# A change to a kernel

A Trainium2 kernel in raw Bass. Each change is traced through the code before it is run; then its result is given, and at the end why.

## The inputs

From the reference program:

~~~python
D_MODEL = 1024
BATCH = 1
SEQ = 2048
DEPTH = 1
ATT_HEADS = 8
ATT_KV_HEADS = 2
HEAD_DIM = 64
ATT_WIDTH = ATT_HEADS * HEAD_DIM
KV_WIDTH = ATT_KV_HEADS * HEAD_DIM
IDX_HEADS = 8
IDX_DIM = 64
TOPK_MAX = 256
Q_BLOCK = 128
ROPE_THETA = 500000.0
ROPE_FRACTION = 4
HG_HEADS = 4
HG_KDIM = 128
HG_VDIM = 128
HG_FWIDTH = HG_HEADS * HG_KDIM
HG_WIDTH = HG_HEADS * HG_VDIM
CHUNK = 64
MIX_WIDTH = ATT_WIDTH + HG_WIDTH
D_FF = ((-(-8 * D_MODEL // 3) + 255) // 256) * 256
NORM_EPS = 1e-6
IN_SPLITS = (ATT_WIDTH, KV_WIDTH, KV_WIDTH, IDX_HEADS * IDX_DIM, IDX_DIM, IDX_HEADS,
             HG_FWIDTH, HG_FWIDTH, HG_WIDTH, HG_WIDTH)
IN_WIDTH = sum(IN_SPLITS)
kernel_name = "hymba_dsa_hgrn2_sandwich_layer"
_drawn_inputs = setup_inputs
def setup_inputs(seed: int = 0) -> dict:
    key = jax.random.key(seed)
    ks = jax.random.split(key, 13)
    f32 = jnp.float32
    def w(k, shape, fan_in):
        return jax.random.normal(k, shape, f32) * (fan_in ** -0.5)
    def gain(k, shape):
        return 1.0 + 0.02 * jax.random.normal(k, shape, f32)
    return {
        "x": jax.random.normal(ks[0], (BATCH, SEQ, D_MODEL), f32),
        "norm_pre_mix": gain(ks[1], (DEPTH, D_MODEL)),
        "w_in": w(ks[2], (DEPTH, D_MODEL, IN_WIDTH), D_MODEL),
        "w_out": w(ks[3], (DEPTH, MIX_WIDTH, D_MODEL), MIX_WIDTH),
        "norm_post_mix": gain(ks[4], (DEPTH, D_MODEL)),
        "hg_lower_bound": jax.random.normal(ks[5], (DEPTH + 1, HG_FWIDTH), f32),
        "hg_out_norm": gain(ks[6], (DEPTH, HG_WIDTH)),
        "norm_pre_ffn": gain(ks[7], (DEPTH, D_MODEL)),
        "w_gate": w(ks[8], (DEPTH, D_MODEL, D_FF), D_MODEL),
        "w_up": w(ks[9], (DEPTH, D_MODEL, D_FF), D_MODEL),
        "w_down": w(ks[10], (DEPTH, D_FF, D_MODEL), D_FF),
        "norm_post_ffn": gain(ks[11], (DEPTH, D_MODEL)),
    }
def setup_inputs(seed=0):
    import zlib
    import numpy as np
    out = dict(_drawn_inputs(seed))
    spreads = {}
    factors = {'norm_post_mix': 3.496,
     'hg_out_norm': 3.459,
     'norm_pre_ffn': 3.443,
     'norm_post_ffn': 4.894}
    for name, (base, spread) in spreads.items():
        noise = np.random.default_rng([zlib.crc32(name.encode()), seed]).standard_normal(out[name].shape)
        drawn = base * np.exp(spread * noise) if base else spread * noise
        out[name] = __import__('jax').numpy.asarray(drawn.astype(out[name].dtype))
    for name, factor in factors.items():
        out[name] = (out[name] * factor).astype(out[name].dtype)
    return out
~~~

## The kernel

This version passes the check below. Parts that the changes do not touch are left out, as marked.

~~~python
from contextlib import ExitStack
import numpy as np
import concourse.bass as bass
from concourse import mybir
F32 = mybir.dt.float32
F32R = mybir.dt.float32r
BF16 = mybir.dt.bfloat16
ALU = mybir.AluOpType
ACT = mybir.ActivationFunctionType
AX_X = mybir.AxisListType.X
P = 128
T, D = 2048, 1024
NB = T // P
KD = D // P
HEADS, KV, HD = 8, 2, 64
# ... lines 16 to 20 left out
FF = 2816
NF = FF // P
# ... lines 23 to 27 left out
IN_W = sum(SPLITS)
# ... lines 29 to 31 left out
CW = 342
W_AT = [KD * sum(w for _, w in CHUNKS[:n]) for n in range(NC_IN)]
# ... lines 34 to 39 left out
SB = 512
NS = T // SB
TS = SB // P
def shape_constants():
# ... lines 44 to 48 left out
    for n, h in enumerate(LEVELS):
# ... lines 50 to 64 left out
        def sb(name, shape):
            return ctx.enter_context(nc.sbuf_tensor(name, shape, F32))
# ... lines 67 to 75 left out
def turned_rows(g, eng, link, kept, rt, b):
    eng.wait_ge(kept.row_in[b % 2], 16 * (b // 2 + 1))
    r = kept.row[:, b % 2, :]
    for c0, n_heads in ((Q0, HEADS + KV), (QI0, IH + 1)):
        x = r[:, c0:c0 + n_heads * HD].rearrange("p (h d) -> p h d", d=HD)
        x1, x2 = x[:, :, 0:ROPE], x[:, :, ROPE:2 * ROPE]
        cos = kept.rope[:, b, 0:1, :].broadcast_to([P, n_heads, ROPE])
        sin = kept.rope[:, b, 1:2, :].broadcast_to([P, n_heads, ROPE])
        for n, (xx, cs) in enumerate(((x1, cos), (x2, sin), (x2, cos), (x1, sin))):
# ... lines 85 to 88 left out
def project_hgrn_phase(nc, a, proj_d, mix_d, kept):
# ... lines 90 to 95 left out
    for n, (s, col) in enumerate(chunks):
# ... lines 97 to 104 left out
    for c in range(1, len(chunks)):
        if chunks[c][0] != chunks[c - 1][0]:
            for i, (load, norm) in enumerate(((-20, -11), (-18, -9), (-16, -7), (-4, -2))):
                e = len(tiles)
                tiles.append(4 * chunks[c][0] + i)
                turned_after[4 * c - 4 + i] = e
                normed_at[4 * c + norm] = e
                loaded_at.setdefault(4 * c + load, []).append(e)
                uses_tile[4 * c + i] = e
    NT = len(tiles)
    with ExitStack() as ctx:
        def sb(name, shape, dt=F32):
            return ctx.enter_context(nc.sbuf_tensor(name, shape, dt))
        def psum(name, shape):
            return ctx.enter_context(nc.psum_tensor(name, shape, F32))
        def sem(name):
            return ctx.enter_context(nc.semaphore("p_" + name))
        h_hi = sb("h_hi", [P, KD, 4 * P], F32R)
        h_lo = sb("h_lo", [P, KD, 4 * P], F32R)
        w_raw = sb("w_raw", [P, KD * CW])
        w_hi = sb("w_hi", [P, 2, KD * CW], F32R)
        w_lo = sb("w_lo", [P, 2, KD * CW], F32R)
        stage = sb("stage", [P, 2, 2, CW])
        xt = kept.xt
        gain = sb("gain_in", [P, D])
        ident = kept.ident
# ... lines 131 to 168 left out
        w_in = [sem("w_in0"), sem("w_in1")]
# ... lines 170 to 173 left out
        w_hi_ready, w_lo_ready = sem("w_hi_ready"), sem("w_lo_ready")
# ... lines 175 to 188 left out
        def enter(key, who):
            use[key] = len(reader)
            reader.append(who)
        def enter_turns(first, end):
            for n in range(first, end):
# ... lines 194 to 198 left out
        for b in range(NB):
            ends = [begin[b]] + [slot_end(b, k) for k in range(SLOTS)]
            for k, what in enumerate((("hqk", "tail"), ("decay0",), ("decay1",), ("level0",), ("decay2",),
# ... lines 202 to 233 left out
        def _(sp):
# ... lines 235 to 238 left out
            def load_w(c, u):
                if c >= 1:
                    sp.wait_ge(w_lo_ready, 2 * (c - 1) + u + 1)
                at, half = W_AT[chunks[c][1]], KD // 2 * width(c)
                sp.dma_start(w_raw[:, half_of(c, u)], a["w_in"][:, at + u * half:at + (u + 1) * half]).then_inc(w_in[u], 16)
            def store(n):
# ... lines 245 to 247 left out
                rows = proj_d[t * P:(t + 2) * P, c0:c0 + w].rearrange("(i p) e -> p i e", p=P)
                sp.dma_start(rows, stage[:, n // 2 % 2, :, 0:w]).then_inc(stored[n // 2 % 2], 16)
            def load_row(b):
# ... lines 251 to 254 left out
                sp.dma_start(row[:, b % 2, :], proj_d[b * P:(b + 1) * P, HQ0:IN_W]).then_inc(row_in[b % 2], 16)
# ... lines 256 to 272 left out
            for n in range(0, NPROD, 2):
                for e in loaded_at.get(n, []):
# ... lines 275 to 280 left out
                if n == 148:
                    wait_pair_full(sp, ("xT", NT - 1))
                    sp.dma_start(kept.causal[:], a["c_causal"]).then_inc(kept.const_in, 16)
                    sp.dma_start(kept.rope[:], a["c_rope"]).then_inc(kept.const_in, 16)
                    for b in range(2):
                        sp.dma_start(kept.row[:, b, 0:HQ0], proj_d[b * P:(b + 1) * P, 0:HQ0]).then_inc(kept.row_in[b], 16)
# ... lines 287 to 291 left out
        def _(pool):
# ... lines 293 to 300 left out
            def dense(first, end):
                for n in range(first, end):
# ... lines 303 to 321 left out
        def _(act):
# ... lines 323 to 334 left out
            def next_hi(c, u):
                act.wait_ge(w_in[u], 16 * (c + 1))
                e = half_of(c, u)
                s.activation(w_hi[:, c % 2, e], w_raw[:, e], ACT.Copy).then_inc(w_hi_ready, 1)
# ... lines 339 to 347 left out
            def dense(first, end):
                for n in range(first, end):
# ... lines 350 to 392 left out
            def store_mix(b):
                act.wait_ge(hg_half, b + 1)
                act.dma_start(mix_d[b * P:(b + 1) * P, ATT:D], mix[:]).then_inc(mix_stored, 16)
# ... lines 396 to 439 left out
        def _(dve):
# ... lines 441 to 451 left out
            def w_low(c, u):
                dve.wait_ge(w_hi_ready, 2 * c + u + 1)
                e = half_of(c, u)
                v.tensor_tensor(w_lo[:, c % 2, e], w_raw[:, e], w_hi[:, c % 2, e].bitcast(F32), ALU.subtract)\
                 .then_inc(w_lo_ready, 1)
            def dense(first, end):
                for n in range(first, end):
# ... lines 459 to 585 left out
            dve.wait_ge(kept.const_in, 2 * 16)
            scratch = decay[:].rearrange("p a m t -> p (a m t)")[:, 0:4 * (KV + HEADS) * ROPE]
            turned_rows(v, dve, link, kept, scratch.rearrange("p (n h d) -> p n h d", n=4, d=ROPE), 0)
# ... lines 589 to 591 left out
        def _(pe):
# ... lines 593 to 599 left out
            def product(n):
# ... lines 601 to 607 left out
                for k in range(KD):
                    if i == 0 and k % (KD // 2) == 0:
                        pe.wait_ge(w_lo_ready, 2 * c + k // (KD // 2) + 1)
                    at = k // (KD // 2) * KD // 2 * CW + k % (KD // 2) * w
                    e = slice(at, at + w)
                    t.matmul(out, h_hi[:, k, tok], w_hi[:, u, e], start=(k == 0), stop=False)
                    t.matmul(out, h_hi[:, k, tok], w_lo[:, u, e], start=False, stop=False)
                    last = t.matmul(out, h_lo[:, k, tok], w_hi[:, u, e], start=False, stop=(k == KD - 1))
                last.then_inc(tile_done, 1)
            def dense(first, end):
                for n in range(first, end):
# ... lines 619 to 682 left out
                levels(b, 0)
                carried(b, 0)
                dense(slot_end(b, 2), slot_end(b, 3))
                decays(b, 2)
                dense(slot_end(b, 3), slot_end(b, 4))
                levels(b, 1)
                carried(b, 1)
                dense(slot_end(b, 4), slot_end(b, 5))
                decays(b, 3)
                output(b, 0)
                dense(slot_end(b, 5), slot_end(b, 6))
                levels(b, 2)
                carried(b, 2)
                output(b, 1)
                dense(slot_end(b, 6), slot_end(b, 7))
                levels(b, 3)
                carried(b, 3)
                key_values(b)
                output(b, 2)
                dense(slot_end(b, 7), slot_end(b, 8))
            output(NB - 1, 3)
            dense(begin[NB], NPROD)
EARLY = tuple(range(1, NS)) + (0,)
LAST = NS - 1
# ... lines 707 to 714 stand in the diff
    FIRST_TWO = min(b for b in range(NB) if pairs_of(b) == 2)
    asked, answered = (1, 4, 7), (2, 5, 8)
    SEARCH = {(0, "A"): (0,), (0, "B"): (1,), (1, "A"): (2,), (2, "A"): (3,), (2, "B"): (4,), (3, "A"): (5,), (4, "A"): (6,),
              (4, "B"): (7,), (5, "A"): (8,), (6, "A"): (9,), (6, "B"): (10,), (7, "A"): (11,)}
    LATE_SEARCH = {(3, "B"): (0, 1), (4, "A"): (2,), (4, "B"): (3, 4), (5, "A"): (5,), (5, "B"): (6, 7),
                   (6, "A"): (8, 9), (6, "B"): (10,), (7, "A"): (11,)}
    def search(b, h, name):
        return (LATE_SEARCH if b and b % TS == 0 else SEARCH).get((h, name), ())
    def own_halvings(t):
        return (1, 0, 1, 0, 1, 1, 1, 0, 1) if NK(t) <= 2 * TOPK else (1, 1, 1, 0, 1, 1, 1, 1, 1)
    COUNTS = len(asked)
    items = []
    for s in EARLY:
        items += [("half", s, i) for i in range(TS)]
        items += [("part", s, 1, n, i) for n in range(2) for i in range(TS)]
    OUTS = [(n, i) for pair_of in range(0, TS, 2) for n in range(2) for i in (pair_of, pair_of + 1)]
    for s in range(NS):
        outs = [("out", s, 0, n, i) for n, i in OUTS]
        if s == 0:
            items += [("turn", 0, 0), ("turn", 0, 1)] + outs[:4]
            FIRST = len(items)
            items += [("turn", 0, 2), outs[4], ("turn", 0, 3)] + outs[5:]
        elif s < LAST:
            items += [outs[0], ("turn", s, 2), outs[1], ("turn", s, 3)] + outs[2:]
        else:
            items += [outs[0], ("turn", s, 2)] + outs[1:5] + [("turn", s, 3)] + outs[5:]
        first = [("up", s, 0, m, half, part) for part in range(2) for m in range(2) for half in range(2)]
        items += [("gap", s, 0), ("gap", s, 1)] + first[:3] + [("gap", s, 2), first[3], ("gap", s, 3)] + first[4:]
        made = 0
        for g, (f0, f1) in enumerate(GROUPS):
# ... lines 745 to 749 left out
            for n in range(2):
                for i in range(TS):
                    items.append(("down", s, g, n, i))
    at = {x: n for n, x in enumerate(items)}
# ... lines 754 to 758 left out
    for x in items:
        if x[0] in ("half", "turn", "gap"):
            h_order[x] = len(h_order)
        if x[0] != "gap":
            done_count[x] = len(done_count) + 1
            if bank_of(x) not in piece:
                piece[bank_of(x)] = len(pieces)
                pieces.append(bank_of(x))
    def added_later(s):
        return 0 < s < LAST
    def read_by(x):
        if x[0] == "part" or (x[0] == "out" and added_later(x[1])) or (x[0] == "down" and x[2] == 0):
            return "act"
        return "low" if x[0] in ("half", "turn") else "dve"
    read_count = {}
    for x in pieces:
        read_count[x] = 1 + (h_order[x] if read_by(x) == "low" else
                             sum(1 for y in pieces[:piece[x]] if read_by(y) == read_by(x)))
    units, unit_first, unit_last = [], [], []
    def units_of(x):
        if x[0] == "up":
            return [x[:5]]
        if x[0] == "part":
            return [("part", 0, x[2], x[3], j) for j in range(4)]
        if x[0] == "out":
            return [("out", x[1], x[2], x[3], j) for j in range(4)]
        f0, f1 = GROUPS[x[2]]
        return [("down", x[1], x[2], x[3], j) for j in range(f1 - f0)]
    unit_no = {}
    for n, x in enumerate(items):
        if x[0] in ("part", "out", "up", "down"):
            for u in units_of(x):
                if u not in unit_no:
                    unit_no[u] = len(units)
                    units.append(u)
# ... lines 794 to 799 stand in the diff
        loads_after.setdefault(freed, []).append(u)
# ... lines 801 to 809 stand in the diff
        weight[key] = w
    KEYS_1 = 2
    def openings(b, h):
        if b < 0:
            return [("keys", 0), ("q", 0)]
        if b == 0 and h == KEYS_1:
            return [("keys", 1)]
        if b + 1 < NB and h == HEADS - 1:
            return [("q", b + 1)]
        if b + 2 < NB and h == HEADS - 2:
            return [("qi", b + 2), ("keys", b + 2)]
        return []
    for b in range(NB):
        for c in range(pairs_of(b + 1) if 2 <= b + 1 < NB else 0):
            w = min(1024, NK(b + 1) - 1024 * c) / 1024
            for h in range(IH):
                slot(("i", b, c, h), 1.05 * w)
        slot(("s", b), 1.5)
        head = (23 * NK(b) / 1024 + 8) / HEADS
        for h in range(HEADS):
            shares = (0.4, 0.3, 0.3) if pairs_of(b) == 2 else (0.5, 0.5)
            if h == HEADS - 2 and b + 2 < NB:
                slot(("O", b, 0), 1.0)
            for name, share in zip("ABC", shares):
                slot((name, b, h), head * share)
# ... lines 835 to 837 left out
    for s in range(-1, NS - 1):
# ... lines 839 to 841 left out
        last = at["out", s + 1, 0, 0, 0] - 1
# ... lines 843 to 846 left out
        beside = sum(BESIDE.get(x, 0) for x in mine)
        each = (sum(weight[k] for k in window) - beside) / sum(x not in BESIDE for x in mine)
        so_far, spent = 0.0, 0.0
        for k in window:
            so_far += weight[k]
            first = done
            while done <= last and spent + BESIDE.get(items[done][0], each) <= so_far + 1e-6:
                spent += BESIDE.get(items[done][0], each)
                done += 1
            fills[k] = (first, done)
        assert done == last + 1
    with ExitStack() as ctx:
        def sb(name, shape, dt=F32):
            return ctx.enter_context(nc.sbuf_tensor(name, shape, dt))
        def sb_two(name, shape, raw_name, raw_shape):
            at = -(-nc.sbuf_base // 32) * 32
            rounded = sb(name, shape, F32R)
            return rounded, nc.alloc_sbuf_tensor_at(raw_name, raw_shape, F32, offset=at)
        def psum(name, shape):
            return ctx.enter_context(nc.psum_tensor(name, shape, F32))
        def sem(name):
            return ctx.enter_context(nc.semaphore("m_" + name))
        ident, causal, row = kept.ident, kept.causal, kept.row
        wis = sb("wis", [P, 2, IH])
        KT, acc_last = sb_two("KT", [P, 3, T], "acc_last", [P, 6, D])
# ... lines 872 to 877 left out
        mid = sb("mid", [P, 1])
        cnt = sb("cnt", [P, 1])
        side = sb("side", [P, 2], mybir.dt.uint8)
        sign = sb("sign", [P, 2])
        goal = sb("goal", [P, 2])
        act_cnt = sb("act_cnt", [P, 1])
        act_sign = sb("act_sign", [P, 2])
        act_goal = sb("act_goal", [P, 2])
        left = sb("left", [P, 1])
        left_all = sb("left_all", [P, 1])
        left_int = sb("left_int", [P, 1], mybir.dt.int32)
        iota8 = sb("iota8", [P, 8])
        top8 = sb("top8", [P, 8])
        want8 = sb("want8", [P, 8])
        use8 = sb("use8", [P, 8], mybir.dt.uint8)
        prob = sb("prob", [P, 2, T])
        mnp = sb("mnp", [P, HEADS, 2])
        nmx = sb("nmx", [P, HEADS])
        den = sb("den", [P, HEADS])
        rden = sb("rden", [P, HEADS])
        pT = sb("pT", [P, 2, 512])
        rel = prob[:, 0, :].rearrange("p (n k) -> p n k", n=2)
        h_at = -(-nc.sbuf_base // 32) * 32
        h_hi = sb("h2_hi", [P, KD, SB], F32R)
# ... lines 902 to 909 stand in the diff
        gain = sb("gain", [P, D])
        ss = sb("ss_d", [P, 12])
        var = sb("var_d", [P, 12])
        rstd = sb("rstd_d", [P, 12])
        mhalf = sb("mhalf_d", [P, 1])
        SA = psum("SA", [P, 2, 1024])
        SC = psum("SC", [P, 512])
        PJ = psum("PJ_d", [P, 3, 512])
        row_in = kept.row_in
        pool_step, dve_step = sem("pool_step"), sem("dve_step")
        iota_ready = sem("iota_ready")
        rows_ready, value0_ready = sem("rows_ready"), sem("value0_ready")
        hi_out = sem("hi_out")
        doubled = {"q": sem("q_doubled"), "qi": sem("qi_doubled")}
        sa_full = sem("sa_full")
        sa_free_act, sa_free_dve, pt_ready = sem("sa_free_act"), sem("sa_free_dve"), sem("pt_ready")
        rel_read = sem("rel_read")
        bias_ready = sem("bias_ready")
        mid_ready, counted = sem("mid_ready"), sem("counted")
        left_ready, left_max = sem("left_ready"), sem("left_max")
        nmx_ready, prob_ready = sem("nmx_ready"), sem("prob_ready")
        pv_done = sem("pv_done")
        att_half = sem("att_half")
        stored = sem("stored")
# ... lines 934 to 939 stand in the diff
        part_in = [sem(f"part_in{n}") for n in range(TS)]
        share_added = sem("share_added")
        x_in = [sem(f"x_in{n}") for n in range(TS)]
        back_in = [sem(f"back_in{n}") for n in range(TS)]
        g_ffn_in, g_mix_in, g_out_in = sem("g_ffn_in"), sem("g_mix_in"), sem("g_out_in")
        tanh_ready, hid_hi_ready, hid_lo_ready = sem("tanh_ready"), sem("hid_hi_ready"), sem("hid_lo_ready")
        ss_ready, rstd_ready = sem("ss_ready"), sem("rstd_ready")
        x1_ready, xn_ready = sem("x1_ready"), sem("xn_ready")
        h_hi_ready, h_lo_ready = sem("h_hi_ready"), sem("h_lo_ready")
        out_ready = sem("out_ready")
        x1_stored = [sem(f"x1_stored{n}") for n in range(TS)]
        out_stored = [sem(f"out_stored{n}") for n in range(TS)]
        use, reader, pt_order, idx_order, hi_order = {}, [], {}, {}, {}
        def enter(key, who):
            use[key] = len(reader)
            reader.append(who)
        def enter_openings(b, h):
            for key in openings(b, h):
                hi_order[key] = len(hi_order)
                enter(key, "dve")
                if key[0] == "qi":
                    enter_slot(("O", b, 0))
        def enter_scores(b, h):
            for p in range(pairs_of(b)):
                enter(("att", b, h, p), "dve")
        def enter_items(first, end):
            for x in items[first:end]:
                if x[0] == "gap":
                    enter(x, "h")
        def enter_slot(key):
            enter_items(*fills.get(key, (0, 0)))
# ... lines 971 to 995 left out
        for key in use:
            who = reader[use[key]]
            if who == "pt":
                _, b, h, p = key
                pair_read.append((pt_ready, pt_order[b, h, min(2 * p + 1, NCH(b) - 1)] + 1))
            elif who == "h":
                pair_read.append((h_lo_ready, h_order[key] + 1))
            else:
                counts[who] += 1
                pair_read.append((sa_free_act if who == "act" else sa_free_dve, counts[who]))
# ... lines 1006 to 1041 left out
        HALF_AT = {s: n % 2 * (KD // 2) for n, s in enumerate(EARLY)}
# ... lines 1043 to 1046 left out
        root_user = [({"mix": x1_ready, "x1": xn_ready, "ff": out_ready}[what], i) for what, i in root_order]
        def share_of(i):
            return (share_a, share_b)[i // 2][:, i % 2, :]
        def wait_summed(eng, s, i):
            if added_later(s):
                eng.wait_ge(share_added, TS * (s - 1) + i + 1)
            else:
                wait_piece_read(eng, ("out", s, 0, 1, i))
        def root_no(s, what, i):
            return 12 * s + root_order.index((what, i))
        def mix_slot(b):
            return (pt_order[b + 1, 0, 0] + 1) % 2 if b + 1 < NB else 0
        block = ctx.enter_context(nc.Block())
        @block.sync
        def _(sp):
            def load_att(b):
                if b >= 2:
                    wait_pair_full(sp, ("q", b - 2))
                if b == 2:
                    sp.wait_ge(value0_ready, 1)
                sp.dma_start(row[:, b % 2, 0:HQ0], proj_d[b * P:(b + 1) * P, 0:HQ0]).then_inc(row_in[b % 2], 16)
            def store(b):
                sp.wait_ge(att_half, b + 1)
                sp.dma_start(mix_d[b * P:(b + 1) * P, 0:ATT], pT[:, mix_slot(b), :]).then_inc(stored, 16)
            def load_unit(u):
# ... lines 1072 to 1077 stand in the diff
                    c0 = m * D + half * SB
                    sp.dma_start(to, a["w_gu"][f, :, c0:c0 + SB]).then_inc(w_in[u % RING], 16)
                else:
                    g, n, j = units[u][2:]
# ... lines 1082 to 1087 stand in the diff
                to = tile[:, 0:TS, HALF_AT[s] * P:HALF_AT[s] * P + D - ATT]
                rows = mix_d[TS * s * P:TS * (s + 1) * P, ATT:D].rearrange("(i p) e -> p i e", p=P)
                sp.dma_start(to, rows).then_inc(half_in[s], 16)
            def store_part(s, i):
                t = TS * s + i
                wait_piece_read(sp, ("part", s, 1, 1, i))
                sp.dma_start(x1_d[t * P:(t + 1) * P, :], acc[:, i, :]).then_inc(part_stored[i], 16)
            def load_part(s, i):
                t = TS * s + i
                if s == LAST:
                    wait_pair_full(sp, ("att", NB - 1, HEADS - 1, pairs_of(NB - 1) - 1))
                    to = acc_last[:, i, :]
                else:
                    wait_piece(sp, ("up", s - 1, NF - 1, 1, 1))
                    to = share_of(i)
                sp.wait_ge(part_stored[i], 16 * s)
                sp.dma_start(to, x1_d[t * P:(t + 1) * P, :]).then_inc(part_in[i], 16)
            def load_mix(s, i):
                t = TS * s + i
                sp.wait_ge(stored, 16 * (t + 1))
                if s == 0:
                    wait_piece(sp, ("half", EARLY[-1], TS - 1))
                sp.dma_start(tile[:, mix_home(i), 0:ATT], mix_d[t * P:(t + 1) * P, 0:ATT]).then_inc(mix_in[i % 2], 16)
            def load_x(s, i):
                t = TS * s + i
                sp.dma_start(tile[:, X_HOME[i], :], a["x"][0, t * P:(t + 1) * P, :]).then_inc(x_in[i], 16)
            def load_back(s, i):
                t = TS * s + i
                sp.wait_ge(x1_stored[i], 16 * (s + 1))
                sp.dma_start(tile[:, BACK_HOME[i], :], x1_d[t * P:(t + 1) * P, :]).then_inc(back_in[i], 16)
            def store_x1(s, i):
                t = TS * s + i
                sp.wait_ge(x1_ready, t + 1)
                sp.dma_start(x1_d[t * P:(t + 1) * P, :], acc_of(s)[:, i, :]).then_inc(x1_stored[i], 16)
# ... lines 1122 to 1129 left out
            def after(n):
                x = items[n]
                s = x[1]
                if n >= 2 and items[n - 2][0] == "part" and items[n - 2][1] > 0 and items[n - 2][3] == 1:
                    store_part(*items[n - 2][1::3])
                if x == ("part", s, 1, 0, 0) and EARLY.index(s) + 2 < NS:
# ... lines 1136 to 1139 left out
                if x == ("part", EARLY[-1], 1, 1, 0):
# ... lines 1141 to 1153 left out
                if x[0] == "out" and s and x[3:] in OUTS[:TS]:
                    i = OUTS.index(x[3:])
                    if i == TS - 1:
                        sp.wait_ge(out_ready, TS * s)
                        load_gain("norm_post_mix", g_mix_in)
                        load_gain_ffn()
                    store_out(s - 1, i)
                    if i == 0:
                        load_back(s - 1, 3)
                    elif i < 3:
                        load_x(s, i + 1)
                if x[0] == "gap":
                    store_x1(s, x[2])
                    if x[2] == TS - 1:
                        load_gain("norm_post_ffn", g_out_in)
                if x == ("down", s, NG - 2, 1, TS - 1):
                    wait_piece(sp, x)
                    if s + 1 < NS:
                        load_mix(s + 1, 0)
                        load_mix(s + 1, 1)
                    load_back(s, 0)
                if x == ("down", s, NG - 1, 1, TS - 1):
                    wait_piece(sp, x)
                    load_back(s, 1)
# ... lines 1178 to 1183 stand in the diff
            for u in range(RING):
                if u == 2:
                    load_halves(EARLY[0])
                if u == 4:
                    load_halves(EARLY[1])
                load_unit(u)
            for b in range(NB):
                if b + 2 < NB:
                    load_att(b + 2)
                if b >= 1:
                    store(b - 1)
                if b == TS:
                    wait_piece(sp, ("turn", 0, 1))
                    load_mix(0, 3)
                for c in range(pairs_of(b + 1) if 2 <= b + 1 < NB else 0):
                    for h in range(IH):
                        fill(("i", b, c, h))
                fill(("s", b))
                for h in range(HEADS):
                    if h == HEADS - 2:
                        fill(("O", b, 0))
                    for name in "ABC"[0:1 + pairs_of(b)]:
                        fill((name, b, h))
            store(NB - 1)
            load_mix(NS - 1, 3)
            for n in range(*TAIL):
                after(n)
            store_out(NS - 1, 0)
            load_back(NS - 1, 3)
# ... lines 1213 to 1218 stand in the diff
        @block.gpsimd
        def _(pool):
            g = nc.gpsimd
            link = linker(pool, pool_step)
            def prep(b):
                turned_rows(g, pool, link, kept, kept.rt, b)
                r = row[:, b % 2, :]
                if b >= 4:
                    pool.wait_ge(rel_read, idx_order[b - 2, pairs_of(b - 2) - 1, IH - 1] + 1)
                g.tensor_copy(V[:, b, :], r[:, V0:V0 + KV * HD])
                g.tensor_scalar(wis[:, b % 2, :], r[:, WI0:WI0 + IH], IDX_SCALE, None, ALU.mult)\
                    .then_inc(rows_ready, 1)
            g.tensor_copy(V[:, 0, :], row[:, 0, V0:V0 + KV * HD]).then_inc(value0_ready, 1)
            prep(1)
            link(g.memset(mhalf[:], -0.5))
            g.iota(iota8[:], [[1, 8]], base=0, channel_multiplier=0,
                   allow_small_or_imprecise_dtypes=True).then_inc(iota_ready, 1)
            def root(n):
                c = slice(n % 12, n % 12 + 1)
                pool.wait_ge(ss_ready, n + 1)
                if n >= 12:
                    used, i = root_user[n % 12]
                    pool.wait_ge(used, TS * (n // 12 - 1) + i + 1)
                link(g.tensor_scalar(var[:, c], ss[:, c], EPS, None, ALU.add))
# ... lines 1243 to 1248 left out
            def fill(key):
                for n in range(*fills.get(key, (0, 0))):
# ... lines 1251 to 1270 left out
        def _(act):
# ... lines 1272 to 1320 left out
            def split_unit(u):
                act.wait_ge(w_in[u % RING], 16 * (u // RING + 1))
                s_.activation(w_hi[:, u % RING, :], w_raw[:, u % RING, :], ACT.Copy).then_inc(w_hi_ready, 1)
# ... lines 1324 to 1335 left out
            def evict(x):
# ... lines 1337 to 1340 left out
                if half == 0 and x[0] == "part" and EARLY.index(s) >= 1:
# ... lines 1342 to 1345 left out
                to = acc[:, i, :] if x[0] == "part" else acc_of(s)[:, i, :]
                s_.activation(to[:, half * 512:(half + 1) * 512], PJ[:, piece[x] % 3, :], ACT.Copy).then_inc(pj_act, 1)
            def tanh(x):
# ... lines 1349 to 1352 left out
                wait(act, hid_lo_ready, NF * s + f - 1)
                s_.activation(act_up[:, f % 2, :], PJ[:, piece[bank_of(x)] % 3, :], ACT.Tanh, scale=0.5).then_inc(tanh_ready, 1)
            def step(n):
                x, y = item_at(n), item_at(n - 1)
                if y[0] in ("part", "out", "down") and read_by(y) == "act":
# ... lines 1358 to 1380 left out
                for u in splits_at.get(n, []):
                    split_unit(u)
            def fill(key):
                for n in range(*fills.get(key, (0, 0))):
# ... lines 1385 to 1414 left out
        def _(dve):
# ... lines 1416 to 1468 left out
            def topk_part(t, part):
# ... lines 1470 to 1473 left out
                if t < 2:
                    if part == 0:
# ... lines 1476 to 1479 left out
                if part == 0:
# ... lines 1481 to 1485 left out
                elif part < 10:
                    if part in answered:
                        answer(t, answered.index(part) + 1)
                    for _ in range(own_halvings(t)[part - 1]):
                        halve(t)
                    if part in asked:
                        ask(t)
                elif part == 10:
                    if part in answered:
# ... lines 1495 to 1511 left out
                            for _ in take8(t):
                                dve.drain()
                    v.tensor_scalar(bias[:, t % 2, 0:NK(t)], score[:, 0:NK(t)], 2.0 / 3 * TAKEN, -NEG, ALU.is_gt,
                                    ALU.mult).then_inc(bias_ready, 1)
            def scores(b, h):
                back = HEADS * b + h - 2
                if back >= 0:
                    bb, hh = divmod(back, HEADS)
                    wait_pair_full(dve, ("pT", bb, hh, pairs_of(bb) - 1))
                dve.wait_ge(bias_ready, b + 1)
                for p in range(pairs_of(b)):
                    key = ("att", b, h, p)
                    w = min(1024, NK(b) - 1024 * p)
                    cols = slice(1024 * p, 1024 * p + w)
                    wait_pair_full(dve, key)
                    least = mnp[:, h, p:p + 1] if pairs_of(b) == 2 else nmx[:, h:h + 1]
                    v.tensor_tensor_reduce(prob[:, h % 2, cols], pair(key)[:, 0:w], bias[:, b % 2, cols], 1.0,
                                           -TAKEN, ALU.add, ALU.min, least).then_inc(sa_free_dve, 1)
                if pairs_of(b) == 2:
                    wait_pair_read(dve, use[key])
                    v.tensor_tensor(nmx[:, h:h + 1], mnp[:, h, 0:1], mnp[:, h, 1:2], ALU.min).then_inc(nmx_ready, 1)
            def attention_half(b):
                dve.wait_ge(pv_done, pt_order[b, HEADS - 1, NCH(b) - 1] + 1)
                link(v.reciprocal(rden[:], den[:]))
                v.tensor_tensor(pT[:, mix_slot(b), :].rearrange("p (h d) -> p h d", d=HD),
# ... lines 1537 to 1543 stand in the diff
                tok = slice(x[2] * P, (x[2] + 1) * P)
                v.tensor_tensor(h_lo[:, k0:k1, tok], heads(turned_at(x), k1 - k0),
                                h_hi[:, k0:k1, tok].bitcast(F32), ALU.subtract)\
                 .then_inc(h_lo_ready, 1)
            def gate(x):
                s, f = x[1:3]
                au = act_up[:, f % 2, :]
                dve.wait_ge(tanh_ready, NF * s + f + 1)
                v.scalar_tensor_tensor(au, au, 1.0, PJ[:, piece[bank_of(x)] % 3, :], ALU.add, ALU.mult).then_inc(pj_dve, 1)
            def hidden(x):
                s, f = x[1:3]
                au = act_up[:, f % 2, :]
                wait_piece(dve, x)
                wait_piece_read(dve, ("up", s, f, 0))
                v.tensor_tensor(au, au, PJ[:, piece[bank_of(x)] % 3, :], ALU.mult).then_inc(pj_dve, 1)
                if f >= HID:
                    wait_piece(dve, ("down", s, (f - HID) // 4, 1, TS - 1))
                wait_piece_read(dve, ("up", s, f, 1))
                v.tensor_scalar(hid[:, f % HID, 0, :], au, 0.5, None, ALU.mult).then_inc(hid_hi_ready, 1)
                dve.wait_ge(hid_hi_ready, NF * s + f + 1)
                v.scalar_tensor_tensor(hid[:, f % HID, 1, :], au, 0.5, hid[:, f % HID, 0, :].bitcast(F32),
                                       ALU.mult, ALU.subtract).then_inc(hid_lo_ready, 1)
            def add_piece(x):
                kind, s, g, half, i = x
                wait_piece(dve, x)
                if kind == "out" and s == LAST:
                    dve.wait_ge(part_in[i], 16 * s)
                elif kind == "out":
                    wait_piece_read(dve, ("part", s, 1, half, i))
                else:
                    wait_piece_read(dve, (kind, s, g - 1, half, i))
# ... lines 1575 to 1605 left out
            def step(n):
# ... lines 1607 to 1625 left out
                for u in splits_at.get(n - 1, []):
# ... lines 1627 to 1629 left out
            def fill(key):
                for n in range(*fills.get(key, (0, 0))):
# ... lines 1632 to 1664 left out
        def _(pe):
            t = nc.tensor
            taken = []
            def take(key):
                assert use[key] == len(taken), key
                taken.append(key)
                wait_pair_free(pe, key)
            def open_split(key):
# ... lines 1673 to 1675 left out
                first = ((K0, K0 + HD, KI0) if what == "keys" else
                         [(Q0 if what == "q" else QI0) + h * HD for h in range(HEADS)])
                take(key)
                for h, c0 in enumerate(first):
# ... lines 1680 to 1718 left out
                    for kb in range(4 * c, min(4 * c + 4, b + 1)):
                        last = t.matmul(SC[:, h * HD:(h + 1) * HD], pT[:, m % 2, (kb % 4) * P:(kb % 4 + 1) * P],
                                        V[:, kb, g * HD:(g + 1) * HD], start=(kb == 0), stop=(kb == b))
                    last.then_inc(pv_done, 1)
            def turn(x, rows):
                if x[0] == "gap":
                    take(x)
                elif piece[x] >= 3:
                    wait_piece_read(pe, pieces[piece[x] - 3])
                for k in range(KD if x[0] == "gap" else KD // 2):
                    last = t.transpose(turned_at(x)[:, k * P:(k + 1) * P], rows[:, k * P:(k + 1) * P], ident[:])
                last.then_inc(sa_full if x[0] == "gap" else piece_done, 1)
            def item(n):
                x = items[n]
                s = x[1]
                if x[0] == "half":
                    pe.wait_ge(half_in[s], 16)
                    turn(x, tile[:, x[2], HALF_AT[s] * P:])
                if x[0] == "turn":
                    pe.wait_ge(mix_in[x[2] % 2], 16 * (2 * s + x[2] // 2 + 1))
                    turn(x, tile[:, mix_home(x[2]), :])
                if x[0] == "gap":
                    pe.wait_ge(xn_ready, TS * s + x[2] + 1)
                    turn(x, tile[:, X_HOME[x[2]], :])
# ... lines 1743 to 1750 stand in the diff
                to = PJ[:, bank % 3, :]
                if x[0] == "up":
                    f, m, second = x[2:5]
                    part = x[5] if f == 0 else None
                    tok = slice(0, SB) if part is None else slice(part * SB // 2, (part + 1) * SB // 2)
                    if f == 0 and m == 0 and second == 0:
                        wait_pair_read(pe, use["gap", s, 2 * part + 1])
                    r = unit_no[x[:5]] % RING
                    for c in range(4 * second, 4 * second + 4):
                        w = slice((c % 4) * P, (c % 4 + 1) * P)
                        t.matmul(to[:, tok], w_hi[:, r, w], h_hi[:, c, tok], start=(c == 0 and part != 1), stop=False)
                        t.matmul(to[:, tok], w_hi[:, r, w], h_lo[:, c, tok], start=False, stop=False)
                        last = t.matmul(to[:, tok], w_lo[:, r, w], h_hi[:, c, tok], start=False,
                                        stop=(c == KD - 1 and part != 0))
                    last.then_inc(piece_done, 1)
                    return
                g, half, i = x[2:]
                tok = slice(i * P, (i + 1) * P)
                if x[0] == "part" and half == 0:
                    wait_piece_read(pe, ("half", s, i))
                if x[0] in ("part", "out"):
                    if x[0] == "out" and g == 0 and half == 0:
                        wait_piece_read(pe, ("turn", s, i))
                    parts = range(4 * g, 4 * g + 4)
                else:
                    parts = range(*GROUPS[g])
                for k in parts:
                    if x[0] == "down" and half == 0 and i == 0:
                        pe.wait_ge(hid_lo_ready, NF * s + k + 1)
                    r = unit_no[x[0], 0 if x[0] == "part" else s, g, half, k - parts[0]] % RING
                    if x[0] == "down":
                        hi, lo = hid[:, k % HID, 0, tok], hid[:, k % HID, 1, tok]
                    else:
                        at_k = HALF_AT[s] + k - parts[0] if x[0] == "part" else k
                        hi, lo = h_hi[:, at_k, tok], h_lo[:, at_k, tok]
                    t.matmul(to, hi, w_hi[:, r, :], start=(k == parts[0]), stop=False)
                    t.matmul(to, hi, w_lo[:, r, :], start=False, stop=False)
                    last = t.matmul(to, lo, w_hi[:, r, :], start=False, stop=(k == parts[-1]))
                last.then_inc(piece_done, 1)
            def fill(key):
                for n in range(*fills.get(key, (0, 0))):
# ... lines 1792 to 1805 left out
                fill(("s", b))
                for h in range(HEADS):
                    if h + 1 < HEADS:
                        scores(b, h + 1)
                    for key in openings(b, h):
                        open_split(key)
                        if key[0] == "qi":
                            fill(("O", b, 0))
                    fill(("A", b, h))
                    for p in range(pairs_of(b)):
                        turn_probs(b, h, p)
                        fill(("BC"[p], b, h))
                        values(b, h, p)
            for n in range(*TAIL):
                item(n)
def layout_in(w_in):
    w = w_in.reshape(KD, P, IN_W).transpose(1, 0, 2)
    return np.concatenate([w[:, :, c:c + n].reshape(P, KD * n) for c, n in CHUNKS], 1)
def layout_gu(w_gate, w_up):
    w = np.stack([w_gate, w_up]).reshape(2, KD, P, NF, P)
    return np.ascontiguousarray(w.transpose(3, 2, 0, 1, 4)).reshape(NF, P, 2 * KD * P)
def build(nc, a, out):
    proj_d = nc.dram_tensor("proj_d", [T, IN_W], F32, kind="Internal").ap()
    mix_d = nc.dram_tensor("mix_d", [T, D], F32, kind="Internal").ap()
    ctx = ExitStack()
# ... lines 1831 to 1837 stand in the diff
def kernel(**inputs):
    import concourse.bacc as bacc
    from concourse.bass_utils import run_bass_kernel_spmd
    given = {n: np.ascontiguousarray(inputs[n]) for n in inputs}
    arrays = {n: given[n] for n in ("x", "norm_pre_mix", "norm_post_mix", "hg_lower_bound", "hg_out_norm",
                                    "norm_pre_ffn", "norm_post_ffn")}
    arrays["w_in"] = layout_in(given["w_in"][0])
    arrays["w_out"] = given["w_out"][0]
    arrays["w_gu"] = layout_gu(given["w_gate"][0], given["w_up"][0])
    arrays["w_down"] = given["w_down"][0]
    arrays.update(shape_constants())
    nc = bacc.Bacc("TRN2", target_bir_lowering=False, num_devices=1)
    a = {n: nc.dram_tensor(f"in_{n}", v.shape, mybir.dt.from_np(v.dtype), kind="ExternalInput").ap()
         for n, v in arrays.items()}
    out = nc.dram_tensor("out_y", (1, T, D), F32, kind="ExternalOutput").ap()
    build(nc, a, out)
    r = run_bass_kernel_spmd(nc, [{f"in_{n}": v for n, v in arrays.items()}], core_ids=[0])
    return r.results[0]["out_y"]
~~~

## The check

Each version is built for the chip and then run in the instruction-level simulator with its race detector on. The run must end, and the outputs must be finite and agree with the reference within bounds. A version can fail by a data race, a semaphore race, a deadlock, NaN or inf, wrong values, a read of memory that it has not written, or a refusal by the build. The simulator fills memory that was never written with NaN and refuses most reads of bytes that still belong to an earlier tile.

## Change 1, to the kernel above

~~~diff
--- before.py
+++ after.py
@@ -707,8 +707,10 @@
 GROUPS = [(f, min(f + 4, NF)) for f in range(0, NF, 4)]
 NG = len(GROUPS)
 HID = 5
+NU = 2 * 4 + 4 * NF + 2 * NF
 RING = 8
-def mixer_phase(nc, a, proj_d, mix_d, x1_d, out, kept):
+SPLIT_KEPT = (1, 2, 3)
+def mixer_phase(nc, a, proj_d, mix_d, x1_d, split_d, out, kept):
     NK = lambda b: (b + 1) * P
     NCH = lambda b: -(-NK(b) // 512)
     pairs_of = lambda b: -(-NK(b) // 1024)
@@ -794,6 +796,18 @@
                     unit_first.append(n)
                     unit_last.append(n)
                 unit_last[unit_no[u]] = n
+    kept_at, home, split_no, stored_no, users = {}, {}, {}, {}, [0] * RING
+    for u, unit in enumerate(units):
+        same = (unit[0],) + unit[2:]
+        if unit[0] != "part" and unit[1] == 0:
+            kept_at[same] = len(kept_at)
+            home[unit] = u
+            users[u % RING] += 1
+            stored_no[u] = users[u % RING]
+        if unit[0] == "part" or unit[1] not in SPLIT_KEPT:
+            split_no[u] = len(split_no)
+    def keeper(u):
+        return home[(units[u][0], 0) + units[u][2:]]
     loads_after, split_step = {}, dict(enumerate((0, 0, 1, 1, 3, 4, 5, 6)))
     for u in range(RING, len(units)):
         freed = unit_last[u - RING]
@@ -801,9 +815,12 @@
         again = u > RING and unit_last[u - 1 - RING] == freed
         split_step[u] = min(max(freed + 2, split_step.get(u - 1, 0) + again), unit_first[u] - 3)
         assert split_step[u] > freed and split_step[u] >= split_step.get(u - 1, 0)
-    splits_at = {}
+    splits_at, stores_after = {}, {}
     for u, n in split_step.items():
-        splits_at.setdefault(n, []).append(u)
+        if u in split_no:
+            splits_at.setdefault(n, []).append(u)
+        if u in stored_no:
+            stores_after.setdefault(n + 2, []).append(u)
     slots, weight = [], {}
     def slot(key, w):
         slots.append(key)
@@ -902,8 +919,8 @@
         h_lo = sb("h2_lo", [P, KD, SB], F32R)
         share_a = nc.alloc_sbuf_tensor_at("share_a", [P, 2, D], F32, offset=h_at + 4 * KD // 2 * SB)
         share_b = nc.alloc_sbuf_tensor_at("share_b", [P, 2, D], F32, offset=h_at + 4 * KD * SB + 4 * KD // 2 * SB)
-        w_hi = sb("wd_hi", [P, RING, SB], F32R)
-        w_lo, w_raw = sb_two("wd_lo", [P, RING, SB], "wd_raw", [P, RING, SB])
+        w_two, w_land = sb_two("wd", [P, RING, 2, SB], "wd_land", [P, RING, 2, SB])
+        w_hi, w_lo, w_raw = w_two[:, :, 0, :], w_two[:, :, 1, :], w_land[:, :, 1, :]
         hid, tile = sb_two("hid", [P, HID, 2, SB], "tile", [P, HID, D])
         act_up = sb("act_up", [P, 2, SB])
         acc = sb("acc", [P, TS, D])
@@ -934,6 +951,7 @@
         piece_done, pj_act, pj_dve = sem("piece_done"), sem("pj_act"), sem("pj_dve")
         w_in = [sem(f"w_in{n}") for n in range(RING)]
         w_hi_ready, w_lo_ready = sem("w_hi_ready"), sem("w_lo_ready")
+        split_stored = [sem(f"split_stored{n}") for n in range(RING)]
         mix_in = [sem("mix_in0"), sem("mix_in1")]
         half_in = {s: sem(f"half_in{s}") for s in EARLY}
         part_stored = [sem(f"part_stored{n}") for n in range(TS)]
@@ -1072,6 +1090,14 @@
                 kind = units[u][0]
                 if u >= RING:
                     wait_piece(sp, items[unit_last[u - RING]])
+                if u - RING in stored_no:
+                    sp.wait_ge(split_stored[u % RING], 16 * stored_no[u - RING])
+                if u not in split_no:
+                    first = keeper(u)
+                    sp.wait_ge(split_stored[first % RING], 16 * stored_no[first])
+                    at = kept_at[(kind,) + units[u][2:]]
+                    sp.dma_start(w_two[:, u % RING].bitcast(F32), split_d[at]).then_inc(w_in[u % RING], 16)
+                    return
                 to = w_raw[:, u % RING, :]
                 if kind == "up":
                     f, m, half = units[u][2:]
@@ -1082,6 +1108,10 @@
                     k = 4 * g + j
                     src = a["w_down" if kind == "down" else "w_out"]
                     sp.dma_start(to, src[k * P:(k + 1) * P, n * SB:(n + 1) * SB]).then_inc(w_in[u % RING], 16)
+            def store_split(u):
+                sp.wait_ge(w_lo_ready, split_no[u] + 1)
+                at = kept_at[(units[u][0],) + units[u][2:]]
+                sp.dma_start(split_d[at], w_two[:, u % RING].bitcast(F32)).then_inc(split_stored[u % RING], 16)
             def load_halves(s):
                 if EARLY.index(s) >= 2:
                     wait_piece(sp, ("half", EARLY[EARLY.index(s) - 2], TS - 1))
@@ -1178,6 +1208,8 @@
                     load_back(s, 2)
                 for u in loads_after.get(n, []):
                     load_unit(u)
+                for u in stores_after.get(n, []):
+                    store_split(u)
             def fill(key):
                 for n in range(*fills.get(key, (0, 0))):
                     after(n)
@@ -1213,6 +1245,8 @@
             for i in range(1, TS):
                 store_out(NS - 1, i)
             sp.wait_ge(stored, 16 * NB)
+            for r in range(RING):
+                sp.wait_ge(split_stored[r], 16 * users[r])
             for i in range(TS):
                 sp.wait_ge(x1_stored[i], 16 * NS)
                 sp.wait_ge(out_stored[i], 16 * NS)
@@ -1537,7 +1571,7 @@
                                 SC[:].rearrange("p (h d) -> p h d", d=HD),
                                 rden[:].unsqueeze(2).broadcast_to([P, HEADS, HD]), ALU.mult).then_inc(att_half, 1)
             def split_unit(u):
-                dve.wait_ge(w_hi_ready, u + 1)
+                dve.wait_ge(w_hi_ready, split_no[u] + 1)
                 v.tensor_tensor(w_lo[:, u % RING, :], w_raw[:, u % RING, :], w_hi[:, u % RING, :].bitcast(F32), ALU.subtract).then_inc(w_lo_ready, 1)
             def turned_low(x, k0, k1):
                 dve.wait_ge(h_hi_ready, h_order[x] + 1)
@@ -1743,8 +1777,11 @@
                 if x[0] in ("half", "turn", "gap"):
                     return
                 for u in units_of(x):
-                    if unit_first[unit_no[u]] == n:
-                        pe.wait_ge(w_lo_ready, unit_no[u] + 1)
+                    v = unit_no[u]
+                    if unit_first[v] == n and v in split_no:
+                        pe.wait_ge(w_lo_ready, split_no[v] + 1)
+                    elif unit_first[v] == n:
+                        pe.wait_ge(w_in[v % RING], 16 * (v // RING + 1))
                 bank = piece[bank_of(x)]
                 if bank >= 3 and not (x[0] == "up" and 1 in x[4:]):
                     wait_piece_read(pe, pieces[bank - 3])
@@ -1831,7 +1868,8 @@
     kept = Carried(nc, ctx)
     project_hgrn_phase(nc, a, proj_d, mix_d, kept)
     x1_d = nc.dram_tensor("x1_d", [T, D], F32, kind="Internal").ap()
-    mixer_phase(nc, a, proj_d, mix_d, x1_d, out, kept)
+    split_d = nc.dram_tensor("split_d", [NU, P, 2, SB], F32, kind="Internal").ap()
+    mixer_phase(nc, a, proj_d, mix_d, x1_d, split_d, out, kept)
     ctx.close()
 _INS = ["x", "norm_pre_mix", "w_in", "w_out", "norm_post_mix", "hg_lower_bound", "hg_out_norm",
         "norm_pre_ffn", "w_gu", "w_down", "norm_post_ffn"]
~~~

### Trace

1. The hunks, in order:
- `NU`, `SPLIT_KEPT` and a `split_d` argument are added.
- Planning tables are added: `kept_at`, `home`, `split_no`, `stored_no`, `users`, `keeper`.
- `splits_at` is filtered by `split_no`, and `stores_after` is new.
- `w_hi`, `w_lo` and `w_raw` become views of `w_two` and `w_land`.
- Eight `split_stored` semaphores are added.
- `load_unit` gets a store wait and a path that loads a kept split. `store_split` is new and is called from `after(n)`.
- The final waits on the sync engine grow.
- The Vector `split_unit` wait and the TensorE operand wait are renumbered.
- `build` allocates the DRAM tensor `split_d`.

2. Counts. The unit order begins with `("part", 0, 1, n, j)`, which is 2*4 = 8 units, numbers 0..7. They are shared by all four `s`, because `units_of` writes 0 for `s`.
Sequence block 0 adds "out" 2*4 = 8, "up" 22*2*2 = 88 and "down" 22*2 = 44, which is 140. `NU = 8 + 88 + 44 = 140`, so `kept_at` runs 0..139 and `split_d[at]` stays in bounds.
Blocks 1..3 add 420 units, none of them in `split_no`. Hence `split_no` has 148 entries: units 0..147 if all of block 0 precedes block 1 in `items`. The loop `for s in range(NS)` gives that order.

3. Keys. For `u` of block 1, `(kind,) + units[u][2:]` equals the `same` key of block 0, and `keeper(u)` looks up `(kind, 0) + units[u][2:]`. For "up" the five-element tuple leaves `(f, m, half)`; for "out" and "down" it leaves `(g, n, j)`. Weights depend only on these fields, not on `s`, so the stored values are the right ones.

4. Views and space. Before, the ring used 8*512*4 = 16 KiB for hi and 16 KiB for the shared lo/raw. `w_two` takes 8*2*512*4 = 32 KiB, the same total. `w_land` has the same shape at the same offset, so `w_land[:, r, 1, :]` lies exactly on `w_two[:, r, 1, :]`. The subtraction in `split_unit` still writes each element over the raw element it reads, with equal access patterns, and hi is disjoint.
Do the matmul slices still work? `w_hi[:, r, w]` has unit inner step within 512 elements, as do `w_hi[:, r, :]` and `w_lo[:, r, :]`.

5. New DMA operands. `w_two[:, u % RING].bitcast(F32)` is [128, 2, 512], 4 KiB contiguous per partition, and `split_d[at]` is [128, 2, 512] F32. Both sides are F32, so the sync queue carries no cast; the Trainium skill's DMA page allows casts only from GpSimd, and the bitcast keeps this clear of that rule. The bytes are moved unchanged, so rounded hi values return rounded.
Would the builder object to a DMA writing under the F32R tensor's name before a matmul reads it? Printed code previously landed raw DMA data under a separate F32 name. No printed line or skill statement forbids the new form, but this point stays a residual risk.

6. Split counters. ACT runs `split_unit(u)` for filtered `u` in ascending order and increments `w_hi_ready` once. DVE waits for `split_no[u] + 1`: unit 0 waits for 1, unit 8 for 9, unit 147 for 148. The total of increments is 148, so none waits for an absent increment. `w_lo_ready` likewise ends at 148. TensorE takes `split_no[v] + 1` for split units.
For unit 148 it takes `w_in[148 % 8 = 4] >= 16*(18 + 1) = 304`. Slot 4 has loads 4, 12, ..., 148, which is 19 loads of 16 = 304. The kept path increments the same semaphore, so the count fits.

7. Can two DMAs on one `w_in[r]` be in flight together? `load_unit(u)` first does `wait_piece(sp, items[unit_last[u - RING]])`. By that item TensorE had waited, at the unit's first item, either for `w_lo_ready` (after ACT waited for `w_in`) or for `w_in` itself. The earlier load has fully landed, with all 16, before the next issues.

8. Slot reuse. A kept load writes hi and lo of slot `u % 8`. The earlier TensorE reads are closed by `wait_piece`. The earlier ACT and DVE accesses came before those matmuls through `w_lo_ready`. A store reading the slot is closed by `sp.wait_ge(split_stored[u % RING], 16 * stored_no[u - RING])`.
First trip: unit 16 follows stored unit 8, `stored_no[8] = 1`, so the wait is for 16. Last: unit 155 follows 147; slot 3 holds units 11, 19, ..., 147, which is 18, so it waits for 288. For a non-kept load such as unit 16, ACT's later write of hi waits for `w_in`, hence also for that store.

9. Does `store_split` read finished data? It waits for `w_lo_ready >= split_no[u] + 1`. DVE had waited for ACT's hi, so both halves are complete. TensorE only reads them concurrently.
The semaphore `split_stored[r]` has a single store in flight, because the next store in that slot follows a load that waited for the previous one. A wait for 16*k cannot be filled by a neighbour.

10. Could the load wait precede its own store on the sync queue, a deadlock? Stores stand at `split_step[u] + 2`. For `u >= RING`, `split_step[u] <= unit_first[u] - 3`, so the store is at most item `unit_first[u] - 1`. The load of `u + 8` stands at `unit_last[u] >= unit_first[u]`. The store is therefore issued at least one item earlier. Units 0..7, whose steps are special, are "part" units and are never stored.

11. Could the store's wait block a load that the split needs? Load `u` is at `freed`, and the assert gives `split_step[u] > freed`. DVE splits at step `split_step[u] + 1`, from `splits_at.get(n - 1, [])`, before item `split_step[u] + 2`. Any unit first used by item `split_step[u] + 2` has its load at an item at least four before that use. The sync engine has therefore issued it already. Stores also come after `loads_after` within one `after(n)`. The remaining lines of the step functions are left out, but none of these waits points forward.

12. DRAM order. The kept load waits for `split_stored[first % RING]` at `16 * stored_no[first]`. Example: unit 148 (first "out" of block 1) has keeper 8, slot 0, value 16. The keeper is 140 units earlier, so its store was issued long before. The Trainium skill's DMA page says that the same queue does not order two DMAs and the completion semaphore does; that semaphore is waited for here. `split_d` is written once per row, before its read.

13. Names and the end. In `load_unit` and `store_split`, `at` is local and the outer dictionary is not used there. In TensorE's `item`, `v` is a plain local. The tail waits `16 * users[r]`, with users 17 or 18 per slot (140 = 4*17 + 4*18), all issued.

14. Weighing. The riskiest new access is the kept load overwriting a ring slot that matmuls and a store were reading. It is closed by `wait_piece` and the `split_stored` wait, and the DRAM read is closed by the keeper's wait. No race, deadlock or value fault follows from the printed lines. What remains is a possible builder objection to a DMA-fed F32R operand. The forecast is a pass.

Verdict before the run: it passes the check (chance of passing: 71 in 100).

### Result

The version passed the check. It also gave the right result on a Trainium2 chip.

## Why change 1 passed

A near version read memory that it had not written, or went out of bounds:

~~~text
RuntimeError: Attempt to read data for sbuf tensor wd_land_9566 (id: 85) accessed memory that's potentially conflicting with
  - wd (line 877, 
~~~

From that version to this one:

~~~diff
--- before.py
+++ after.py
@@ -1097,5 +1097,5 @@
                     sp.wait_ge(split_stored[first % RING], 16 * stored_no[first])
                     at = kept_at[(kind,) + units[u][2:]]
-                    sp.dma_start(w_land[:, u % RING], split_d[at]).then_inc(w_in[u % RING], 16)
+                    sp.dma_start(w_two[:, u % RING].bitcast(F32), split_d[at]).then_inc(w_in[u % RING], 16)
                     return
                 to = w_raw[:, u % RING, :]
@@ -1112,5 +1112,5 @@
                 sp.wait_ge(w_lo_ready, split_no[u] + 1)
                 at = kept_at[(units[u][0],) + units[u][2:]]
-                sp.dma_start(split_d[at], w_land[:, u % RING]).then_inc(split_stored[u % RING], 16)
+                sp.dma_start(split_d[at], w_two[:, u % RING].bitcast(F32)).then_inc(split_stored[u % RING], 16)
             def load_halves(s):
                 if EARLY.index(s) >= 2:
~~~

The place where this could most easily break is the name under which the shared ring bytes are moved. `w_two` (`wd`) and `w_land` (`wd_land`) are two tensors over the same bytes. ACT writes `w_hi` and Vector writes `w_lo`, both views of `w_two`; only the raw load writes through `w_land`, into half 1.

`store_split` saves both halves after `w_lo_ready`, when all of them were last written as `wd`. It reads `w_two[:, u % RING].bitcast(F32)`, the writers' own name. The kept load writes that name too, and the matmuls read it.

The near version used `w_land[:, u % RING]` for both DMAs. Its message, a read for `wd_land` "potentially conflicting with" `wd`, fits the store: the other reads under `wd_land`, by ACT and Vector through `w_raw`, are the same in the version that passed. Which `store_split` it was is not shown, since the message as printed names no instruction; likely it was the first. The near load would leave the matmuls reading `wd` bytes written as `wd_land`; that fault alone was not run.

The rule is the check's: most reads of bytes that still belong to another tensor are refused. It comes from the check's text and the message, not from a skill page.

Order is held separately: `sp.wait_ge(split_stored[u % RING], 16 * stored_no[u - RING])` guards slot reuse, and the keeper's wait guards the read of `split_d`.

The trace in hindsight. The forecast was right. Steps 8, 9 and 12 carried the forecast: slot reuse, store and DRAM read each have a full semaphore wait. The near version had the same waits and failed, so they alone did not decide the result. Recounted: 8 + 88 + 44 = 140 rows, 148 splits, 16 * 19 = 304 on slot 4, 18 stores or 288 on slot 3, 4*17 + 4*18 = 140.

The gap is the name. Step 5 asked only whether a DMA may write under the F32R tensor, left it as "a residual risk", and step 9 showed the store's data finished without asking which tensor owns it. The result settles step 5: build, simulator and chip accepted the bitcast DMA. Step 11 admits that the step functions are left out, and its "before item" for the Vector split rests on them.

To carry over. When a change adds a DMA over bytes that two tensors share, check for each read that the bytes were last written under the name being read, besides checking that semaphores order the accesses.
